# Two-layer transformer backbone step with differential attention, gMLP and Fourier branches

A Trainium2 kernel in Tile, and a series of changes to it. Each change is traced through the code, then its result is given.

The kernel runs two layers over 1152 tokens, eight sample tiles and one prompt tile of 128 rows each. `start` computes layer 0's scale and shift on the tensor engine while it loads and normalizes the nine input tiles, and `make_h_pair` transposes them through PSUM, applies scale and shift, and splits them into high and low `F32R` parts in `Hc`. In each layer `attention` runs as a generator over heads and query tiles, and two `Stream` objects interleave projections, gMLP and Fourier inputs, the layer's gate and the next modulation with it by a running budget. Then follow the Fourier branch, the output projection, the residual and the closing normalization. Buffers come from tagged pools with one to four slots per tag, and the semaphores follow from the tracked reads and writes of each tile.

## The inputs

The reference program's inputs, by name, type and shape:

~~~text
x_prompt: float32 [1, 128, 1024]
x_sample: float32 [1, 1024, 1024]
c: float32 [1, 1024]
cache_k: float32 [1, 2, 4, 128, 128]
cache_v: float32 [1, 2, 4, 128, 128]
c_ctx: float32 [1024]
w_ada: float32 [2, 1024, 3072]
b_ada: float32 [2, 3072]
w_in: float32 [2, 1024, 3328]
w_out: float32 [2, 1024, 1024]
lam_q1: float32 [2, 64]
lam_k1: float32 [2, 64]
lam_q2: float32 [2, 64]
lam_k2: float32 [2, 64]
subln_w: float32 [2, 128]
fourier_w: float32 [2, 4, 64, 64]
gmlp_ws: float32 [2, 4, 128, 128]
gmlp_bs: float32 [2, 4, 128]
ln_g: float32 [2, 1024]
ln_b: float32 [2, 1024]
~~~

## The kernel

This version passes the check below. Parts that the changes do not touch are left out, as marked.

~~~python
import math
from contextlib import ExitStack
import numpy as np
import concourse.bass as bass
import concourse.tile as tile
from concourse import mybir
from concourse._compat import with_exitstack
F32 = mybir.dt.float32
F32R = mybir.dt.float32r
AF = mybir.ActivationFunctionType
ALU = mybir.AluOpType
AX = mybir.AxisListType
D = 1024
L = 2
H = 4
SEQ_S = 1024
SEQ_P = 128
NT = 9
TOK = 1152
CH = 384
KT = 8
ALPHA = (2.0 * L) ** 0.25
LN_EPS = 1e-5
RMS_EPS = 1e-5
LAM_INIT = [0.8 - 0.6 * math.exp(-0.3 * l) for l in range(L)]
SWAP = [k ^ 16 for k in range(32)]
PACE = 2
SHARE = [1, 1, 1, 1]
EARLY, LATE = 200, 0
MODS_POOL = (1, 5)
MHEAD = 2
MFILL = 500
START_X = (1, 2, 0, 1, 1, 1, 1, 2)
START_W = (0, 0, 1, 2, 0, 0, 0, 0)
H_POOL = ()
AFF = 3
NACT = ()
NEARLY = 6
FILL = [1500, 1500, 1700, 3000]
U_Q, U_K, U_V, U_G, U_F, U_GF, U_U, U_VM, U_GM = 0, 4, 8, 12, 16, 18, 20, 22, 24
X_TAGS = {"wr": ("wraw", "woraw", "wada", "tabr", "mr", "ba"), "z": ("zz", "sh", "gt", "vT", "gmt", "gmg", "fot", "vs", "bd", "pqp", "ws", "kc", "vc", "Pp", "modacc"), "Q": ("Q", "bdr", "wsr", "h32"),
          "sq": ("sq", "wft", "dftp", "msq", "bds", "cb")}
X_BUFS = {"wr": 2, "z": 3, "Q": 2, "sq": 3, "X": 2}
X_TAGS = {n: t for t, names in X_TAGS.items() for n in names}
def f(ap):
    return ap.bitcast(F32)
@with_exitstack
def backbone_step(ctx, tc, xs, xp, cT, w_ada, b_ada, w_in, w_out, ckT, cv, lamv, wf, wsT, bsT,
                  ln_g, ln_b, cst, rope, dft, y_s, y_p, new_k, new_v):
    nc = tc.nc
    pe, dve, act, pool, sp = nc.tensor, nc.vector, nc.scalar, nc.gpsimd, nc.sync
    cp = ctx.enter_context(tc.tile_pool(name="cp", bufs=1))
    hp = ctx.enter_context(tc.tile_pool(name="hp", bufs=1))
    wp = ctx.enter_context(tc.tile_pool(name="wp", bufs=3))
    bp = ctx.enter_context(tc.tile_pool(name="bp", bufs=1))
    st = ctx.enter_context(tc.tile_pool(name="st", bufs=4))
    ps = ctx.enter_context(tc.tile_pool(name="ps", bufs=1, space=bass.MemoryType.PSUM))
    dr = ctx.enter_context(tc.tile_pool(name="dr", bufs=1, space=bass.MemoryType.DRAM))
    def psS(shape=(128, 3, 512), name="S"):
        return ps.tile(list(shape), F32, name=name, tag="S", bufs=2)
    def psM(shape=(128, 512), name="mm"):
        return ps.tile(list(shape), F32, name=name, tag="mm", bufs=2)
    def tW(shape, name="w", dt=F32R):
        return wp.tile(list(shape), dt, name=name, tag="W", bufs=3)
    def tX(shape, name="x", dt=F32):
        tag = X_TAGS.get(name, "X")
        return wp.tile(list(shape), dt, name=name, tag=tag, bufs=X_BUFS[tag])
    def tB(tag, shape, name, dt=F32R):
        return bp.tile(list(shape), dt, name=name, tag=tag, bufs=2)
    def tR(shape=(128, TOK), name="r", dt=F32):
        return bp.tile(list(shape), dt, name=name, tag="R", bufs=3)
    def tP(shape=(128, TOK), name="p", dt=F32):
        return bp.tile(list(shape), dt, name=name, tag="P", bufs=3)
    def tA(shape=(128, 2, NT, 256), name="a", dt=F32R):
        return bp.tile(list(shape), dt, name=name, tag="A", bufs=1)
    def small(shape, name, bufs=3, dt=F32):
        return st.tile(list(shape), dt, name=name, tag=name, bufs=bufs)
    cs = cp.tile([128, 256], F32, name="cs")
    sp.dma_start(cs, cst[:, 0:256])
    ident, onesm = cs[:, 0:128], cs[:, 128:256]
    rp = cp.tile([128, 2, SEQ_S], F32, name="rp")
    epsr = cp.tile([128, 1], F32, name="epsr")
    halfn = cp.tile([128, 1], F32, name="halfn")
    dve.memset(epsr, RMS_EPS)
    dve.memset(halfn, -0.5)
    sel2 = cp.tile([128, 2, 2], F32, name="sel2")
    dve.memset(sel2, 0.0)
    for c in range(2):
        dve.memset(sel2[:, c, c:c + 1], 1.0)
    csil = cp.tile([128, KT, 2], F32, name="csil")
    cb = tX([128, 34], "cb")
    modT = [cp.tile([128, 2, KT, 2], F32, name=f"modT{l}") for l in range(L)]
    gate_d = dr.tile([L, 2, D], F32, name="gate_d")
    x1_d = [dr.tile([128, D], F32, name=f"x1_{t}") for t in range(NT)]
    mix_d = [dr.tile([128, NT, 6, 128], F32, name=f"mix_{l}") for l in range(L)]
    neglam = cp.tile([128, L], F32, name="neglam")
    subs = cp.tile([128, L], F32, name="subs")
    def silu_c():
        sp.dma_start(cb, cT)
        c_in = cb[:, 0:16]
        e = tX([128, KT * 2], "gt")
        t = act.activation(e, c_in, AF.Tanh, scale=0.5)
        with tc.issue_after(t.ins):
            act.preload_act_table_set("natural_log_exp_and_others")
        dve.tensor_scalar(e, e, 0.5, 0.5, op0=ALU.mult, op1=ALU.add)
        c2 = csil.rearrange("p k c -> p (k c)")
        dve.tensor_tensor(c2, c_in, e, op=ALU.mult)
    def small_consts():
        lt = tB("K", [128, 512], "lamt", F32)
        sp.dma_start(lt, lamv.partition_broadcast(128))
        pr = tB("V", [128, 256], "lamp", F32)
        dve.tensor_tensor(pr, lt[:, 0:256], lt[:, 256:512], op=ALU.mult)
        s = tX([128, 4], "gt")
        dve.tensor_reduce(s, pr.rearrange("p (a d) -> p a d", a=4), axis=AX.X, op=ALU.add)
        act.activation(s, s, AF.Exp)
        for l in range(L):
            dve.scalar_tensor_tensor(neglam[:, l:l + 1], s[:, L + l:L + l + 1], -LAM_INIT[l], s[:, l:l + 1],
                                     op0=ALU.add, op1=ALU.subtract)
            dve.tensor_scalar(subs[:, l:l + 1], cb[:, 32 + l:33 + l], -0.5 * (1.0 - LAM_INIT[l]), None, op0=ALU.mult)
    def mods_bias(l, part):
        ba = tX([2, D], "ba")
        sp.dma_start(ba, b_ada[l, part * D:(part + 1) * D].partition_broadcast(2))
        return ba
    def mods_finish(l, part, acc, ba):
        for n in range(2):
            dve.tensor_tensor(ba[:, n * 512:(n + 1) * 512], acc[n], ba[:, n * 512:(n + 1) * 512], op=ALU.add)
        if part == 2:
            sp.dma_start(gate_d[l], ba)
            return
        pt = psM((128, KT, 2), "modt")
        for kt in range(KT):
            pe.transpose(pt[:, kt, :], ba[:, kt * 128:(kt + 1) * 128], ident[0:2, 0:2])
        if part == 1:
            dve.tensor_scalar(modT[l][:, 1], pt, 1.0, None, op0=ALU.add)
        else:
            dve.tensor_copy(modT[l][:, 0], pt)
    def mods(l, part):
        acc = [tX([128, D], "macc") for _ in range(2)]
        for kt in range(KT):
            w = tX([128, D], "wada")
            sp.dma_start(w, w_ada[l, kt * 128:(kt + 1) * 128, part * D:(part + 1) * D])
            for c in range(2):
                k = csil[:, kt, c:c + 1]
                if kt == 0:
                    dve.tensor_scalar(acc[c], w, k, None, op0=ALU.mult)
                elif c == 1 and kt in MODS_POOL:
                    act.activation(w, w, AF.Copy, scale=k)
                    pool.tensor_tensor(acc[c], acc[c], w, op=ALU.add)
                else:
                    dve.scalar_tensor_tensor(acc[c], w, k, acc[c], op0=ALU.mult, op1=ALU.add)
            yield 1000
        ba = mods_bias(l, part)
        mres = psS((2, 2, 512), "mres")
        for n in range(2):
            for c in range(2):
                pe.matmul(mres[:, n], lhsT=sel2[:, c], rhs=acc[c][:, n * 512:(n + 1) * 512], start=c == 0, stop=c == 1)
        mods_finish(l, part, [mres[:, n] for n in range(2)], ba)
        yield 1000
    def norm_stats(src):
        bs = small([128, 2, 6], "bns")
        for i in range(2):
            dve.bn_stats(bs[:, i], src[:, i * 512:(i + 1) * 512])
        mv = small([128, 2], "mv")
        dve.bn_aggr(mv, bs)
        rs = small([128, 2], "rs")
        dve.tensor_scalar(rs[:, 0:1], mv[:, 1:2], LN_EPS, None, op0=ALU.add)
        pool.tensor_tensor(rs[:, 1:2], rs[:, 0:1], halfn, op=ALU.pow)
        return mv[:, 0:1], rs[:, 1:2]
    def normalize(dst, src, on_act=False):
        mu, rstd = norm_stats(src)
        if on_act:
            nb = small([128, 1], "nb")
            dve.scalar_tensor_tensor(nb, mu, -1.0, rstd, op0=ALU.mult, op1=ALU.mult)
            act.activation(dst, src, AF.Identity, bias=nb, scale=rstd)
        else:
            dve.tensor_scalar(dst, src, mu, rstd, op0=ALU.subtract, op1=ALU.mult)
    def load_x0(t):
        if t in (5, 6, 8):
            xn = tX((128, D), "x0") if t == 5 else tB("K" if t == 6 else "V", (128, D), "x0", F32)
        else:
            xn = (tR if t % 2 else tP)((128, D), "x0")
        sp.dma_start(xn, xp if t == 8 else xs[t * 128:(t + 1) * 128])
        return xn
    Hc = {}
    def new_h():
        for c in range(3):
            Hc[c] = hp.tile([128, 2, KT, CH], F32R, name=f"H{c}", tag=f"H{c}", bufs=1)
    def make_h(l, t, xn):
        cnd = 1 if t == 8 else 0
        c, o = t // 3, (t % 3) * 128
        for half in range(2):
            ks = slice(half * 4, half * 4 + 4)
            h32 = tX([128, 4, 128], "h32")
            pt = psS((128, 4, 128), "xt")
            for j in range(4):
                kt = half * 4 + j
                pe.transpose(pt[:, j, :], xn[:, kt * 128:(kt + 1) * 128], ident)
            for j in range(4):
                kt = half * 4 + j
                sc, sh = modT[l][:, 1, kt, cnd:cnd + 1], modT[l][:, 0, kt, cnd:cnd + 1]
                if half == 0 or l:
                    act.activation(h32[:, j], pt[:, j], AF.Identity, bias=sh, scale=sc)
                else:
                    dve.tensor_scalar(h32[:, j], pt[:, j], sc, sh, op0=ALU.mult, op1=ALU.add)
            hi, lo = Hc[c][:, 0, ks, o:o + 128], Hc[c][:, 1, ks, o:o + 128]
            act.activation(hi, h32, AF.Copy)
            pool.tensor_tensor(lo, h32, f(hi), op=ALU.subtract)
    def make_h_pair(l, c, kp, xs3):
        h32 = tX([128, 2, CH], "h32")
        if c == 1 and kp % 2 == 0:
            pts = [psM((128, CH), "xt") for _ in range(2)]
        else:
            pt = psS((128, 2, 512), "xt")
            pts = [pt[:, 0, :CH], pt[:, 1, :CH]]
        for j in range(2):
            kt = 2 * kp + j
            pt = pts[j]
            for i, xn in enumerate(xs3):
                pe.transpose(pt[:, i * 128:(i + 1) * 128], xn[:, kt * 128:(kt + 1) * 128], ident)
            for cnd, sl in ((0, slice(0, 256 if c == 2 else CH)), (1, slice(256, CH))):
                if cnd == 0 or c == 2:
                    sc, sh = modT[l][:, 1, kt, cnd:cnd + 1], modT[l][:, 0, kt, cnd:cnd + 1]
                    if j and c >= AFF:
                        dve.tensor_scalar(h32[:, j, sl], pt[:, sl], sc, sh, op0=ALU.mult, op1=ALU.add)
                    else:
                        act.activation(h32[:, j, sl], pt[:, sl], AF.Identity, bias=sh, scale=sc)
        ks = slice(2 * kp, 2 * kp + 2)
        hi, lo = Hc[c][:, 0, ks], Hc[c][:, 1, ks]
        act.activation(hi, h32, AF.Copy)
        (pool if c * 4 + kp in H_POOL else dve).tensor_tensor(lo, h32, f(hi), op=ALU.subtract)
    def start(proj):
        raw = [hp.tile([128, 3, KT, 256], F32, name="wa", tag=f"H{c}", bufs=1) for c in (1, 2)]
        raw.append(tA((128, 2, KT, 256), "wa", F32))
        raw = [r[:, i] for r in raw for i in range(r.shape[1])]
        xn = []
        Hc[0] = hp.tile([128, 2, KT, CH], F32R, name="H0", tag="H0", bufs=1)
        z = psS(name="z")
        def project(q):
            for kt in (2 * q, 2 * q + 1):
                for i in range(3):
                    for n, (a, b) in enumerate(((0, 0), (0, 1), (1, 0))):
                        pe.matmul(z[:, i, :CH], lhsT=proj.w[i][:, a, kt, :], rhs=Hc[0][:, b, kt, :],
                                  start=kt == 0 and n == 0, stop=kt == KT - 1 and n == 2)
        for q in range(4):
            cols = slice(q * 256, q * 256 + 256)
            for part in (1, 0):
                b = 2 * q + 1 - part
                w = raw[b]
                sp.dma_start(w, w_ada[0, :, part * D + q * 256:part * D + q * 256 + 256].rearrange("(k p) n -> p k n", p=128))
                if b == 3:
                    small_consts()
                for _ in range(START_X[b]):
                    xn.append(load_x0(len(xn)))
                    if len(xn) <= NEARLY:
                        normalize(xn[-1], xn[-1], on_act=len(xn) in NACT)
                for _ in range(START_W[b]):
                    proj.load_to(proj.loaded, "wraw2" if proj.loaded else "wraw")
                acc = psM((2, 256), "macc")
                for kt in range(KT):
                    pe.matmul(acc, lhsT=csil[:, kt, :], rhs=w[:, kt], start=kt == 0, stop=kt == KT - 1)
                sb = tX([2, 256], "modacc")
                act.activation(sb, acc, AF.Copy)
                pt = psM((128, 2, 2), "modt")
                for j in range(2):
                    pe.transpose(pt[:, j], sb[:, j * 128:(j + 1) * 128], ident[0:2, 0:2])
                bias = cb[:, 16 + part * KT + 2 * q:18 + part * KT + 2 * q].unsqueeze(2).to_broadcast([128, 2, 2])
                dve.scalar_tensor_tensor(modT[0][:, part, 2 * q:2 * q + 2], pt, float(part), bias,
                                         op0=ALU.add, op1=ALU.add)
            make_h_pair(0, 0, q, xn[:3])
            if q:
                project(q - 1)
                proj.units[q - 1].begin()
        project(3)
        sp.dma_start(rp, rope)
        for c in (1, 2):
            Hc[c] = hp.tile([128, 2, KT, CH], F32R, name=f"H{c}", tag=f"H{c}", bufs=1)
        late = []
        for i in range(NEARLY, 6):
            normalize(xn[i], xn[i], on_act=i + 1 in NACT)
        for kp in range(4):
            make_h_pair(0, 1, kp, xn[3:6])
            if kp < 3:
                late.append(proj.units[kp].chunk(0, z[:, kp, :CH]))
        for g in late:
            if g:
                g()
        for _ in proj.gen(range(0, 3), together=True, chunks=(1,)):
            pass
        for i in range(max(NEARLY, 6), 9):
            normalize(xn[i], xn[i], on_act=i + 1 in NACT)
        for kp in range(4):
            make_h_pair(0, 2, kp, xn[6:9])
    def load_unit(l, u, hi, lo, eng=pool, name="wraw"):
        raw = tX([128, KT, 128], name)
        sp.dma_start(raw, w_in[l, u].rearrange("p (k m) -> p k m", k=KT))
        act.activation(hi, raw, AF.Copy)
        eng.tensor_tensor(lo, raw, f(hi), op=ALU.subtract)
    def load_w128(l, u, name="wraw"):
        w = tW([128, 2, KT, 128], "w128")
        load_unit(l, u, w[:, 0], w[:, 1], name=name)
        return w
    def load_w256(l, u):
        whi, wlo = tW([128, KT, 256], "whi"), tW([128, KT, 256], "wlo")
        for j in range(2):
            load_unit(l, u + j, whi[:, :, j * 128:(j + 1) * 128], wlo[:, :, j * 128:(j + 1) * 128], dve if j else pool)
        return whi, wlo
    def mm_dims(w, c, late=None):
        z = psM((128, CH), "z")
        n = 0
        for kt in range(KT):
            for a, b in ((0, 0), (0, 1), (1, 0)):
                pe.matmul(z, lhsT=w[:, a, kt, :], rhs=Hc[c][:, b, kt, :], start=n == 0, stop=n == 23)
                n += 1
            if kt == 3 and late:
                late()
            yield 486
        return z
    def mm_tok(w, ts):
        z = psM((128, len(ts), 256), "zt")
        for i, t in enumerate(ts):
            c, o = t // 3, (t % 3) * 128
            n = 0
            for kt in range(KT):
                for a in range(2):
                    pe.matmul(z[:, i, :], lhsT=Hc[c][:, a, kt, o:o + 128],
                              rhs=w[0][:, kt, :], start=n == 0, stop=False)
                    n += 1
                yield 218
            for kt in range(KT):
                pe.matmul(z[:, i, :], lhsT=Hc[c][:, 0, kt, o:o + 128],
                          rhs=w[1][:, kt, :], start=False, stop=kt == KT - 1)
                if kt % 2:
                    yield 218
        return z
    def silu_to(dst, z, tmp):
        act.activation(tmp, z, AF.Exp, scale=-1.0)
        act.activation(tmp, tmp, AF.Ln, bias=1.0)
        act.activation(tmp, tmp, AF.Exp, scale=-1.0)
        dve.tensor_tensor(dst, z, tmp, op=ALU.mult)
    def rotate(z, c, scale, dst, prompt):
# ... lines 341 to 350 left out
        dst = zz[:, :n] if dst is None else dst[:, sl]
        dve.tensor_tensor(dst, zz[:, :n], sh[:, :n], op=ALU.add)
        return dst
    def split_k(K, sl, src):
        for m, a, b in ((0, 0, 64), (1, 64, 0)):
            act.activation(K[a:a + 64, m, sl], src[a:a + 64], AF.Copy)
            pool.tensor_tensor(K[b:b + 64, m, sl], src[a:a + 64], f(K[a:a + 64, m, sl]), op=ALU.subtract)
    res = {}
    class KUnit:
        def __init__(self, l, h):
            self.u = (l, U_K + h)
            self.l, self.h = l, h
        def begin(self):
            K = self.K = tB("K", [128, 2, TOK], "K")
            kp = self.kp = small([128, 128], "kp", 2)
            kc = tX([128, 128], "kc")
            sp.dma_start(kc, ckT[self.l, self.h])
            split_k(K, slice(SEQ_S, TOK), kc)
            res["k", self.l, self.h] = K, kp
        def chunk(self, c, z):
            r = rotate(z, c, 1.0, None, self.kp)
            split_k(self.K, slice(c * CH, c * CH + r.shape[1]), r)
            if c == 2:
                sp.dma_start(new_k[self.l, self.h], self.kp)
    class QUnit:
        def __init__(self, l, h):
            self.u = (l, U_Q + h)
            self.key = ("q", l, h)
        def begin(self):
            self.r, self.p = tR(name="qr"), small([128, 128], "qp", 2)
            res[self.key] = self.r, self.p
        def chunk(self, c, z):
            rotate(z, c, 0.125, self.r, self.p)
    class VUnit:
        def __init__(self, l, h):
            self.u = (l, U_V + h)
            self.l, self.h = l, h
        def begin(self):
            V = self.V = tB("V", [128, 2, NT, 128], "V")
            self.vp = small([128, 128], "vp", 2)
            vc = tX([128, 128], "vc")
            sp.dma_start(vc, cv[self.l, self.h])
            act.activation(V[:, 0, 8], vc, AF.Copy)
            pool.tensor_tensor(V[:, 1, 8], vc, f(V[:, 0, 8]), op=ALU.subtract)
            res["v", self.l, self.h] = V, self.vp
        def chunk(self, c, z):
            vT = tX([128, CH], "vT")
            act.activation(vT, z, AF.Copy)
            return lambda: self.turn(c, vT)
        def turn(self, c, vT):
            V = self.V
            pt = psM((128, 3, 128), "vt")
            for j in range(3):
                pe.transpose(pt[:, j], vT[:, j * 128:(j + 1) * 128], ident)
            n = 3 if c < 2 else 2
            sl = slice(3 * c, 3 * c + n)
            act.activation(V[:, 0, sl], pt[:, :n], AF.Copy)
            if c == 2:
                act.activation(self.vp, pt[:, 2], AF.Copy)
                sp.dma_start(new_v[self.l, self.h], self.vp)
            dve.tensor_tensor(V[:, 1, sl], pt[:, :n], f(V[:, 0, sl]), op=ALU.subtract)
    class GUnit:
        def __init__(self, l, u, key):
            self.u = (l, u)
            self.key = key
        def begin(self):
            self.gs = res[self.key] = tR(name="gs")
        def chunk(self, c, z):
            silu_to(self.gs[:, c * CH:(c + 1) * CH], z, tX([128, CH], "gt"))
    finished = set()
    class Units:
        def __init__(self, units):
            self.units, self.w, self.loaded = units, {}, 0
        def load_to(self, i, name="wraw"):
            while self.loaded <= min(i, len(self.units) - 1):
                self.w[self.loaded] = load_w128(*self.units[self.loaded].u, name)
                self.loaded += 1
# ... lines 428 to 448 left out
        def __init__(self, *gens):
            self.gens, self.debt = list(gens), 0.0
        def fill(self, ns):
            self.debt += ns
            while self.gens and self.debt > 0:
                try:
                    self.debt -= next(self.gens[0])
                except StopIteration:
                    self.gens.pop(0)
            if not self.gens:
                self.debt = 0.0
        def until(self, *units):
            while self.gens and not finished.issuperset(units):
                self.debt = 0.0
                self.fill(1)
        def drain(self):
            self.fill(float("inf"))
            self.debt = 0.0
    def softmax_diff(l, p1, p2, zz, name):
        rz = small([128, 2], "rz")
        dve.reciprocal(rz, zz)
        pool.tensor_scalar(p2, p2, rz[:, 1:2], neglam[:, l:l + 1], op0=ALU.mult, op1=ALU.mult)
        return dve.scalar_tensor_tensor(p1, p1, rz[:, 0:1], p2, op0=ALU.mult, op1=ALU.add)
    def square_o(o, n):
        sq = tX([128, 256], "sq")
        act.activation(sq[:, :n], o, AF.Square)
        return sq
    def finish_o(l, o, ms, sq, n, gs, sl):
        pe.matmul(ms, lhsT=onesm, rhs=sq[:, :n], start=True, stop=True)
        dve.scalar_tensor_tensor(gs[:, sl], o, subs[:, l:l + 1], gs[:, sl], op0=ALU.mult, op1=ALU.mult)
        m = tX([128, 256], "msq")[:, :n]
        act.activation(m, ms, AF.Identity, bias=epsr)
        act.activation(sq[:, :n], m, AF.Ln)
        act.activation(sq[:, :n], sq[:, :n], AF.Exp, scale=-0.5)
        pool.tensor_tensor(m, m, sq[:, :n], op=ALU.mult)
        pool.tensor_tensor(m, m, sq[:, :n], op=ALU.mult)
        pool.tensor_tensor(gs[:, sl], gs[:, sl], sq[:, :n], op=ALU.mult)
        dve.scalar_tensor_tensor(gs[:, sl], m, 3.0, gs[:, sl], op0=ALU.subtract, op1=ALU.mult)
    class Head:
        def __init__(self, l, h):
            self.l, self.h = l, h
            (self.K, self.kp), (self.qr, self.qp) = (res.pop((n, l, h)) for n in "kq")
        def begin_values(self):
            (self.V, self.vp), self.gs = (res.pop((n, self.l, self.h)) for n in "vg")
        def pack(self, p):
            qr, qs = self.qr, slice(p * 256, p * 256 + 256)
            Q = self.Q = tX([128, 3, 256], "Q", F32R)
            act.activation(Q[0:64, 0], qr[0:64, qs], AF.Copy)
            act.activation(Q[64:128, 0], qr[0:64, qs], AF.Copy)
            act.activation(Q[64:128, 1], qr[64:128, qs], AF.Copy)
            act.activation(Q[0:64, 1], qr[64:128, qs], AF.Copy)
            pool.tensor_tensor(Q[0:64, 2], qr[0:64, qs], f(Q[0:64, 0]), op=ALU.subtract)
            pool.tensor_tensor(Q[64:128, 2], qr[64:128, qs], f(Q[64:128, 1]), op=ALU.subtract)
            return Q
        def score(self, Q, i, m, zz):
            S, K = psS(), self.K
# ... lines 505 to 514 left out
            P = tP(name="P")
# ... lines 516 to 518 left out
        def transpose(self, i, a):
            if i % 2 == 0:
                self.A = tA()
            T = psS((128, 3, 4, 128), "T")
            ql = slice((i % 2) * 128, (i % 2) * 128 + 128)
            for kt in range(NT):
                pe.transpose(T[:, kt // 3, kt % 3, :], a[:, kt * 128:(kt + 1) * 128], ident)
            hi = self.A[:, 0, :, ql].rearrange("p (c k) q -> p c k q", c=3)
            lo = self.A[:, 1, :, ql].rearrange("p (c k) q -> p c k q", c=3)
            act.activation(hi, T[:, :, 0:3], AF.Copy)
            dve.tensor_tensor(lo, T[:, :, 0:3], f(hi), op=ALU.subtract)
        def values(self, p):
            pv = psS((128, 2, 256), "pv")
            for kt in range(NT):
                for e, (a, b) in enumerate(((0, 0), (0, 1), (1, 0))):
                    pe.matmul(pv[:, 0, :], lhsT=self.V[:, a, kt, :], rhs=self.A[:, b, kt, :],
                              start=kt == 0 and e == 0, stop=kt == 8 and e == 2)
            sq = square_o(pv[:, 0], 256)
            return lambda: finish_o(self.l, pv[:, 0], pv[:, 1], sq, 256, self.gs, slice(p * 256, (p + 1) * 256))
        def store(self):
            sp.dma_start(mix_d[self.l][:, :, self.h, :], self.gs.rearrange("p (t k) -> p t k", t=NT))
        def prompt(self):
# ... lines 541 to 543 left out
            P = tX([128, 2, 128], "Pp")
            for m in range(2):
                S = psM((128, 128), "sp")
# ... lines 547 to 563 left out
    def attention(l, fill):
        hd = Qn = None
        turn = None
        done = None
        side = Stream()
        for n in range(8 * H + 2):
            h, i = min(n // 8, H - 1), n % 8
            if n < 8 * H:
                if i == 0:
                    fill.until((l, U_K + h), (l, U_Q + h), (l, U_V + h))
                    hd = Head(l, h)
                    Qn = hd.pack(0)
                if i % 2 == 0:
                    Q = Qn
                zz = small([128, 2], "zz2", 4)
                with tc.high_priority(offset=EARLY):
                    p1 = hd.score(Q, i, 0, zz)
                with tc.high_priority(offset=EARLY):
                    side.fill(1)
                yield h, 0
                with tc.high_priority(offset=EARLY):
                    p2 = hd.score(Q, i, 1, zz)
                if i % 2 == 0 and i < 6:
                    Qn = hd.pack(i // 2 + 1)
                with tc.high_priority(offset=EARLY):
                    side.fill(1)
                yield h, 1
            if done:
                if done[1] == 0:
                    fill.until((l, U_G + done[0].h))
                    done[0].begin_values()
                with tc.high_priority(offset=EARLY):
                    finish = done[0].values(done[1])
                with tc.high_priority(offset=EARLY):
                    side.fill(1)
                yield h, 2
                with tc.high_priority(offset=EARLY):
                    finish()
                if done[1] == 0:
                    side.gens.append(done[0].prompt())
                if done[1] == 3:
                    with tc.high_priority(offset=EARLY):
                        side.drain()
                    done[0].store()
                done = None
            if turn:
                th, ti, ta = turn
                with tc.high_priority(offset=EARLY):
                    th.transpose(ti, ta)
                if ti % 2 == 1:
                    done = th, ti // 2
                turn = None
                with tc.high_priority(offset=EARLY):
                    side.fill(1)
                yield h, 3
            if n < 8 * H:
                with tc.high_priority(offset=EARLY):
                    softmax_diff(l, p1, p2, zz, "s")
                turn = hd, i, p1
    TG = [[0, 1], [2, 3], [4, 5], [6, 7], [8]]
# ... lines 624 to 657 left out
    def local_f(l):
        ff = [tX((128, 4, 256), "ff") for _ in range(2)]
        fp = small([128, 1, 256], "fp", 1)
        res["f", l] = ff, fp
        w = load_w256(l, U_F)
        for ts in TG:
            z = yield from mm_tok(w, ts)
            t = ts[0] % 4
            act.activation(fp if ts[0] == 8 else ff[ts[0] // 4][:, t:t + 2], z, AF.Copy)
    def local_gmlp(l):
# ... lines 668 to 671 left out
        for j in range(2):
# ... lines 673 to 695 left out
            yield 1000
    def split(hi, lo, src, eng=None):
        act.activation(hi, src, AF.Copy)
        (eng or pool).tensor_tensor(lo, src, f(hi), op=ALU.subtract)
    def fourier_weights(l, j):
# ... lines 701 to 705 left out
        bds = tX([128, 2, 128], "bds")
        sp.dma_start(bds, cst[:, 256:512].rearrange("p (q k) -> p q k", q=2))
        for q in range(2):
            pe.matmul(pw[:, q], lhsT=bds[:, q], rhs=wt, start=True, stop=True)
        for g in range(2):
            r = slice(64 * g, 64 * g + 64)
            dve.tensor_copy(bd[r, :, 64 * g:64 * g + 64], pw[r])
        bdr = tX([128, 2, 2, 128], "bdr", F32R)
        split(bdr[:, 0], bdr[:, 1], bd)
        return bdr
    def fourier_tables(l, eo, tab):
        for hf in range(2):
            raw = tX((128, 2, 512), "tabr")
            sp.dma_start(raw, dft[eo, hf].rearrange("p (a n) -> p a n", a=2))
            sl = slice(2 * hf, 2 * hf + 2)
            split(tab[0][:, sl], tab[1][:, sl], raw, dve if hf else pool)
    PASSES = ((0, 0), (0, 1), (1, 0))
    def local_fourier(l):
        gsf = [res.pop(("gf", l, j)) for j in range(2)]
        ff, fp = res.pop(("f", l))
        tab = {1: (tB("K", [128, 4, 512], "tabk"), tB("V", [128, 4, 512], "tabv"))}
        fourier_tables(l, 1, tab[1])
        yield 0
        bdr, fo = [], []
        for j in range(2):
            cj = slice(j * 128, (j + 1) * 128)
            w = tW((128, 4, 4, 128), "fo")
            fo.append(w)
            for eo, op in ((1, ALU.subtract), (0, ALU.add)):
                t = tX((128, 4, 128), "fot")
                dve.tensor_tensor(t, ff[0][:, :, cj], ff[1][:, :, cj], op=op)
                split(w[:, 2 * eo], w[:, 2 * eo + 1], t)
            yield 0
        ta = tA((128, 2, 4, 512), "taba")
        tab[0] = ta[:, 0], ta[:, 1]
        fourier_tables(l, 0, tab[0])
        dftp = tX((128, 256), "dftp")
        sp.dma_start(dftp, cst[:, 512:768])
        for j in range(2):
            cj = slice(j * 128, (j + 1) * 128)
            bdr = fourier_weights(l, j)
            w = fo[j]
            PQ = tW((128, 2, 2, 2, 256), "PQ")
            F = res["F", l, j] = tR(name="F")
            sp_ = psS((128, 256), "dftp")
            pe.matmul(sp_, lhsT=fp[:, 0, cj], rhs=dftp, start=True, stop=True)
            pq = tX((128, 2, 256), "pqp", F32R)
            act.activation(pq[:, 0], sp_, AF.Copy)
            dve.tensor_tensor(pq[:, 1], sp_, f(pq[:, 0]), op=ALU.subtract)
            yield 500
            e512 = small([128, 2, 2], "e512", 2, F32R)
            for eo in (1, 0):
                s = psM((128, 2, 256), "dft")
                n = 0
                for lt in range(4):
                    for a, b in PASSES:
                        pe.matmul(s, lhsT=w[:, 2 * eo + a, lt, :], rhs=tab[eo][b][:, lt, :],
                                  start=n == 0, stop=n == 11)
                        n += 1
                    yield 650
                act.activation(PQ[:, 0, :, eo, :], s, AF.Copy)
                dve.tensor_tensor(PQ[:, 1, :, eo, :], s, f(PQ[:, 0, :, eo, :]), op=ALU.subtract)
            for b in range(2):
                dve.tensor_copy(e512[:, b], f(PQ[:, b, 1, 0, 0:1]).to_broadcast([128, 2]))
                dve.memset(f(PQ[:, b, 1, 0, 0:1]), 0.0)
            uv = psS((128, 3, 512), "uv")
            for n, (a, b) in enumerate(PASSES):
                pe.matmul(uv[:, 2, 128:130], lhsT=bdr[:, a, 0], rhs=e512[:, b], start=n == 0, stop=n == 2)
            for q in range(2):
                for n, (a, b) in enumerate(PASSES):
                    pe.matmul(uv[:, q], lhsT=bdr[:, a, q], rhs=PQ[:, b, q], start=n == 0, stop=n == 2)
            n = 0
            for q in range(2):
                for a, b in PASSES:
                    pe.matmul(uv[:, 2, 0:128], lhsT=bdr[:, a, q], rhs=pq[:, b, q * 128:(q + 1) * 128],
                              start=n == 0, stop=n == 5)
                    n += 1
            yield 2500
            U = uv[:, 0].rearrange("p (e k) -> p e k", e=2)
# ... lines 785 to 787 left out
            act.activation(F[:, SEQ_S:], uv[:, 2, 0:128], AF.Copy)
            dve.tensor_tensor(F[:, 0:512].rearrange("p (k e) -> p e k", e=2), U, vs, op=ALU.add)
            dve.tensor_tensor(F[:, 1022:513:-2], U[:, 0, 1:], vs[:, 0, 1:], op=ALU.subtract)
            dve.tensor_tensor(F[:, 1023:512:-2], U[:, 1], vs[:, 1], op=ALU.subtract)
            (pool if j == 0 else dve).tensor_tensor(F, F, gsf[j], op=ALU.mult)
    def load_w_out(l):
        wo = {}
        def load(kt, hi, lo):
            raw = tX((128, D), "woraw")
            sp.dma_start(raw, w_out[l, kt * 128:(kt + 1) * 128, :])
            split(hi, lo, raw, dve if kt % 2 else pool)
            wo[kt] = hi, lo
        for kt, tg in ((0, "V"), (1, "K")):
            t = tB(tg, [128, 2, D], "wob")
            load(kt, t[:, 0], t[:, 1])
            yield 0
        yield "proj"
        h2 = hp.tile([128, 6, D], F32R, name="wo2", tag="H2", bufs=1)
# ... lines 806 to 808 left out
        yield "fourier"
        t = tB("V", [128, 2, D], "wob")
        load(7, t[:, 0], t[:, 1])
        ta = tA((128, 4, D), "woa")
# ... lines 813 to 815 left out
    MIX = (0, 1, 2, 3, 6, 7, 4, 5)
    def out_proj(l, wo):
        gate = tR((128, D), "gate")
        ln = tB("K", [128, 2, D], "ln", F32)
        lng, lnb = ln[:, 0], ln[:, 1]
        sp.dma_start(gate, gate_d[l, 0:1, :].partition_broadcast(128))
        sp.dma_start(lng, ln_g[l:l + 1].partition_broadcast(128))
        sp.dma_start(lnb, ln_b[l:l + 1].partition_broadcast(128))
        F = [res.pop(("F", l, j)) for j in range(2)]
        if l + 1 < L:
            new_h()
        for t in (0, 1, 2, 3, 4, 5, 8, 6, 7):
# ... lines 828 to 830 left out
            sp.dma_start(x, x1_d[t] if l else (xp if t == 8 else xs[t * 128:(t + 1) * 128]))
            mx = tW((128, 2, KT, 128), "mx")
            split(mx[:, 0, 0:6], mx[:, 1, 0:6], mr, dve if t == 8 else pool)
            for j in range(2):
                split(mx[:, 0, 6 + j], mx[:, 1, 6 + j], F[j][:, t * 128:(t + 1) * 128])
            r = tX((128, D), "rr")
            for n in range(2):
                z = psM((128, 512), "y")
                ns = slice(n * 512, (n + 1) * 512)
                i = 0
                for k, kt in enumerate(MIX):
                    for a, b in PASSES:
                        pe.matmul(z, lhsT=mx[:, a, k, :], rhs=wo[kt][b][:, ns], start=i == 0, stop=i == 23)
                        i += 1
                dve.tensor_tensor(r[:, ns], z, gate[:, ns], op=ALU.mult)
                dve.scalar_tensor_tensor(r[:, ns], x[:, ns], ALPHA, r[:, ns], op0=ALU.mult, op1=ALU.add)
            if t in (5, 8):
                c = 1 if t == 5 else 0
                sp.dma_start(gate, gate_d[l, c:c + 1, :].partition_broadcast(128))
            normalize(r, r, on_act=True)
            pool.tensor_tensor(r, r, lng, op=ALU.mult)
            dve.tensor_tensor(r, r, lnb, op=ALU.add)
            if l + 1 < L:
                sp.dma_start(x1_d[t], r)
                normalize(x, r, on_act=True)
                make_h(l + 1, t, x)
            else:
                sp.dma_start(y_p if t == 8 else y_s[t * 128:(t + 1) * 128], r)
    def projection(l):
        units = []
        for h in range(H):
            units += [KUnit(l, h), VUnit(l, h), QUnit(l, h), GUnit(l, U_G + h, ("g", l, h))]
        return Units(units)
    silu_c()
    proj = projection(0)
    start(proj)
    for l in range(L):
        if l:
            proj = projection(l)
        fill = Stream(proj.gen(range(0, 3), together=True, chunks=(0, 1, 2) if l else (2,)), proj.gen(range(3, 4 * H)),
                      local_vm(l), local_u(l), local_f(l))
        extra = [mods(l, 2)] + ([mods(l + 1, 0), mods(l + 1, 1)] if l + 1 < L else [])
        extra = Stream(*extra)
        with tc.manual_schedule(engines={mybir.EngineType.PE}):
            for n, (h, step) in enumerate(attention(l, fill)):
                fill.fill(FILL[h] * SHARE[step])
                if h >= MHEAD:
                    extra.fill(MFILL)
        extra.drain()
        fill.drain()
        wo = load_w_out(l)
        post = Stream(local_gmlp(l))
        fill.gens.append(Units([GUnit(l, U_GF + j, ("gf", l, j)) for j in range(2)]).gen(range(2)))
        fill.fill(1000)
        four = None
        while fill.gens:
            post.fill(700)
            fill.fill(1500)
        post.drain()
        four = Stream(local_fourier(l))
        four.drain()
        try:
            while True:
                next(wo)
        except StopIteration as e:
            wo = e.value
        out_proj(l, wo)
def _constants():
    g = np.arange
    cst = np.zeros((128, 768), np.float32)
    cst[:, 0:128] = np.eye(128)
# ... lines 902 to 930 left out
def kernel(**inputs):
# ... lines 932 to 935 left out
    arrays = {
        "xs": a["x_sample"][0],
        "xp": a["x_prompt"][0],
        "cT": np.concatenate([np.stack([a["c"][0], a["c_ctx"]], -1).reshape(KT, 128, 2).transpose(1, 0, 2)
                              .reshape(128, 16), a["b_ada"][0, :2 * D].reshape(16, 128).T, a["subln_w"].T], 1),
        "w_ada": a["w_ada"],
        "b_ada": a["b_ada"].reshape(L, 1, 3 * D)[:, 0],
        "w_in": a["w_in"].reshape(L, KT, 128, 26, 128).transpose(0, 3, 2, 1, 4).reshape(L, 26, 128, 1024),
        "w_out": a["w_out"],
        "ckT": a["cache_k"][0].transpose(0, 1, 3, 2),
# ... lines 946 to 959 left out
    args = [nc.dram_tensor(k, v.shape, mybir.dt.from_np(v.dtype), kind="ExternalInput").ap()
            for k, v in arrays.items()]
    args += [nc.dram_tensor(f"out_{k}_dram", s, F32, kind="ExternalOutput").ap() for k, s in outs.items()]
# ... lines 963 to 968 left out
~~~

## The check

Each version is built for the chip and then run in the instruction-level simulator with its race detector on. The run must end, and the outputs must be finite and agree with the reference within bounds. A version can fail by a data race (a PSUM bank conflict among them), a semaphore race, a deadlock, NaN or inf, wrong values, a read of memory that it has not written, or a refusal by the build. The simulator fills memory that was never written with NaN and refuses most reads of bytes that still belong to an earlier tile. Tile gives a tile its slot at its first write; tiles of one tag take their slots in the order in which the code first writes them, while other ready work may be reordered; a deadlock over slots is found when the kernel is built.

## Change 1, to the kernel above

~~~diff
--- before.py
+++ after.py
@@ -30,16 +30,17 @@
 MODS_POOL = (1, 5)
 MHEAD = 2
 MFILL = 500
-START_X = (1, 2, 0, 1, 1, 1, 1, 2)
+START_X = (1, 1, 1, 1, 1, 1, 1, 2)
 START_W = (0, 0, 1, 2, 0, 0, 0, 0)
 H_POOL = ()
 AFF = 3
 NACT = ()
 NEARLY = 6
+SPLIT = ()
 FILL = [1500, 1500, 1700, 3000]
 U_Q, U_K, U_V, U_G, U_F, U_GF, U_U, U_VM, U_GM = 0, 4, 8, 12, 16, 18, 20, 22, 24
 X_TAGS = {"wr": ("wraw", "woraw", "wada", "tabr", "mr", "ba"), "z": ("zz", "sh", "gt", "vT", "gmt", "gmg", "fot", "vs", "bd", "pqp", "ws", "kc", "vc", "Pp", "modacc"), "Q": ("Q", "bdr", "wsr", "h32"),
-          "sq": ("sq", "wft", "dftp", "msq", "bds", "cb")}
+          "sq": ("sq", "wft", "dftp", "msq", "bds", "cb", "cs4")}
 X_BUFS = {"wr": 2, "z": 3, "Q": 2, "sq": 3, "X": 2}
 X_TAGS = {n: t for t, names in X_TAGS.items() for n in names}
 def f(ap):
@@ -88,6 +89,7 @@
     for c in range(2):
         dve.memset(sel2[:, c, c:c + 1], 1.0)
     csil = cp.tile([128, KT, 2], F32, name="csil")
+    cs4 = tX([128, KT, 4], "cs4", F32R)
     cb = tX([128, 34], "cb")
     modT = [cp.tile([128, 2, KT, 2], F32, name=f"modT{l}") for l in range(L)]
     gate_d = dr.tile([L, 2, D], F32, name="gate_d")
@@ -105,6 +107,8 @@
         dve.tensor_scalar(e, e, 0.5, 0.5, op0=ALU.mult, op1=ALU.add)
         c2 = csil.rearrange("p k c -> p (k c)")
         dve.tensor_tensor(c2, c_in, e, op=ALU.mult)
+        dve.tensor_copy(cs4[:, :, 0:2], csil)
+        dve.tensor_tensor(cs4[:, :, 2:4], csil, f(cs4[:, :, 0:2]), op=ALU.subtract)
     def small_consts():
         lt = tB("K", [128, 512], "lamt", F32)
         sp.dma_start(lt, lamv.partition_broadcast(128))
@@ -255,17 +259,30 @@
                         normalize(xn[-1], xn[-1], on_act=len(xn) in NACT)
                 for _ in range(START_W[b]):
                     proj.load_to(proj.loaded, "wraw2" if proj.loaded else "wraw")
-                acc = psM((2, 256), "macc")
-                for kt in range(KT):
-                    pe.matmul(acc, lhsT=csil[:, kt, :], rhs=w[:, kt], start=kt == 0, stop=kt == KT - 1)
-                sb = tX([2, 256], "modacc")
+                n = 4 if b in SPLIT else 2
+                acc = psM((n, 256), "macc")
+                if b in SPLIT:
+                    for hf in range(2):
+                        hl = tB("KV"[hf], (128, 2, 4, 256), "was")
+                        split(hl[:, 0], hl[:, 1], w[:, 4 * hf:4 * hf + 4], dve)
+                        for e, m in ((0, 4), (1, 2)):
+                            for k in range(4):
+                                kt = 4 * hf + k
+                                pe.matmul(acc[0:m], lhsT=cs4[:, kt, 0:m], rhs=hl[:, e, k],
+                                          start=kt == e == 0, stop=e == 1 and kt == KT - 1)
+                else:
+                    for kt in range(KT):
+                        pe.matmul(acc, lhsT=csil[:, kt, :], rhs=w[:, kt], start=kt == 0, stop=kt == KT - 1)
+                sb = tX([n, 256], "modacc")
                 act.activation(sb, acc, AF.Copy)
-                pt = psM((128, 2, 2), "modt")
+                pt = psM((128, 2, n), "modt")
                 for j in range(2):
-                    pe.transpose(pt[:, j], sb[:, j * 128:(j + 1) * 128], ident[0:2, 0:2])
+                    pe.transpose(pt[:, j], sb[:, j * 128:(j + 1) * 128], ident[0:n, 0:n])
+                m = modT[0][:, part, 2 * q:2 * q + 2]
                 bias = cb[:, 16 + part * KT + 2 * q:18 + part * KT + 2 * q].unsqueeze(2).to_broadcast([128, 2, 2])
-                dve.scalar_tensor_tensor(modT[0][:, part, 2 * q:2 * q + 2], pt, float(part), bias,
-                                         op0=ALU.add, op1=ALU.add)
+                dve.scalar_tensor_tensor(m, pt[:, :, 0:2], float(part), bias, op0=ALU.add, op1=ALU.add)
+                if n == 4:
+                    dve.tensor_tensor(m, m, pt[:, :, 2:4], op=ALU.add)
             make_h_pair(0, 0, q, xn[:3])
             if q:
                 project(q - 1)
~~~

The change spreads the `load_x0` calls in `START_X` differently, adds a `cs4` tile under tag `sq` that `silu_c` fills, and adds a split-precision path that the empty `SPLIT` leaves unused. Two things are to be checked: whether `xn[:3]` holds three loaded tiles at the first `make_h_pair(0, 0, q, xn[:3])`, and whether `cs4` and `cb` share the three `sq` slots without blocking a later tile.

`b = 2 * q + 1 - part` takes the values 0 and 1 while `q` is 0, and the first two entries of `START_X` are 1 and 1. `xn` holds two tiles when `make_h_pair(0, 0, q, xn[:3])` is first called, and the slice returns two without complaint. For `c == 0` the PSUM tile is `pt = psS((128, 2, 512), "xt")`, and the loop `for i, xn in enumerate(xs3)` transposes into columns 0 to 255 of each half. The activation then reads `pt[:, sl]` with `sl` equal to `slice(0, CH)`, columns 0 to 383. The last 128 columns have no writer.

In tag `sq`, `sp.dma_start(cb, cT)` is the first write, and `cb` is read until the `bias` at `b == 7`. `cs4` follows, and with `SPLIT = ()` its last reader is the subtraction in `silu_c`. Its slot returns there, two of three stay open, and nothing blocks.

The fault is the read of the unwritten columns. On a chip their leftovers would enter tokens 256 to 383 of `Hc[0]`.

Verdict: it reads memory that it has not written, or goes out of bounds.

Result: the version read memory that it had not written, or went out of bounds.

~~~text
RuntimeError: Attempt to read data for psum tensor xt_173 (id: 6) accessed memory that's partially uninitialized
~~~

## Change 2, to the kernel above

~~~diff
--- before.py
+++ after.py
@@ -28,9 +28,9 @@
 SHARE = [1, 1, 1, 1]
 EARLY, LATE = 200, 0
 MODS_POOL = (1, 5)
-MHEAD = 2
-MFILL = 500
-START_X = (1, 2, 0, 1, 1, 1, 1, 2)
+MSTART = 0
+MFILL = 300
+START_X = (1, 1, 1, 0, 1, 1, 1, 3)
 START_W = (0, 0, 1, 2, 0, 0, 0, 0)
 H_POOL = ()
 AFF = 3
@@ -39,7 +39,7 @@
 FILL = [1500, 1500, 1700, 3000]
 U_Q, U_K, U_V, U_G, U_F, U_GF, U_U, U_VM, U_GM = 0, 4, 8, 12, 16, 18, 20, 22, 24
 X_TAGS = {"wr": ("wraw", "woraw", "wada", "tabr", "mr", "ba"), "z": ("zz", "sh", "gt", "vT", "gmt", "gmg", "fot", "vs", "bd", "pqp", "ws", "kc", "vc", "Pp", "modacc"), "Q": ("Q", "bdr", "wsr", "h32"),
-          "sq": ("sq", "wft", "dftp", "msq", "bds", "cb")}
+          "sq": ("sq", "wft", "dftp", "msq", "bds", "cb", "cs4")}
 X_BUFS = {"wr": 2, "z": 3, "Q": 2, "sq": 3, "X": 2}
 X_TAGS = {n: t for t, names in X_TAGS.items() for n in names}
 def f(ap):
@@ -247,7 +247,7 @@
                 b = 2 * q + 1 - part
                 w = raw[b]
                 sp.dma_start(w, w_ada[0, :, part * D + q * 256:part * D + q * 256 + 256].rearrange("(k p) n -> p k n", p=128))
-                if b == 3:
+                if b == 1:
                     small_consts()
                 for _ in range(START_X[b]):
                     xn.append(load_x0(len(xn)))
@@ -874,7 +874,7 @@
         with tc.manual_schedule(engines={mybir.EngineType.PE}):
             for n, (h, step) in enumerate(attention(l, fill)):
                 fill.fill(FILL[h] * SHARE[step])
-                if h >= MHEAD:
+                if n >= MSTART:
                     extra.fill(MFILL)
         extra.drain()
         fill.drain()
~~~

The change redistributes the `load_x0` calls in `START_X`, calls `small_consts` at `b == 1`, starts the `extra` stream at the first attention step with a smaller `MFILL`, and lists an unused name, `cs4`. Two things are to be checked: whether `xn[:3]` holds three loaded tiles at every `make_h_pair(0, 0, q, xn[:3])`, and whether the earlier `macc` tiles of `mods` always get their `X` slots.

At `q == 0` the loop runs `b` equal to 0 and 1, and `START_X = (1, 1, 1, 0, 1, 1, 1, 3)` loads one tile in each. The third tile is loaded at `b == 2`, after the first `make_h_pair`; the calls for `q` from 1 to 3 do see three. In that first call `xs3` has two entries, so `pe.transpose(pt[:, i * 128:(i + 1) * 128], ...)` fills columns 0 to 255. With `c == 0` the slice for `cnd == 0` is `slice(0, CH)`, and `act.activation` reads columns 0 to 383 of the `xt` tile. Columns 256 to 383 are read without ever being written, already for `j == 0`.

A `mods` writes its two `macc` tiles first at `kt == 0`, and their last readers are the `mres` matmuls of the same `mods`. Those read `sel2` and `acc` only, so a pair gives both `X` slots back without waiting for the next `mods`. `local_f`, which takes the `ff` tiles, stands last in `fill`.

All of that belongs to `attention` and likely leaves no circle over the `X` slots, which would be found when the kernel is built; the unwritten PSUM columns are read in `start`.

Verdict: it reads memory that it has not written, or goes out of bounds.

Result: the version read memory that it had not written, or went out of bounds.

~~~text
RuntimeError: Attempt to read data for psum tensor xt_181 (id: 6) accessed memory that's partially uninitialized
~~~

## Change 3, to the kernel above

~~~diff
--- before.py
+++ after.py
@@ -30,6 +30,7 @@
 MODS_POOL = (1, 5)
 MHEAD = 2
 MFILL = 500
+TAIL = 4
 START_X = (1, 2, 0, 1, 1, 1, 1, 2)
 START_W = (0, 0, 1, 2, 0, 0, 0, 0)
 H_POOL = ()
@@ -156,10 +157,10 @@
                 pe.matmul(mres[:, n], lhsT=sel2[:, c], rhs=acc[c][:, n * 512:(n + 1) * 512], start=c == 0, stop=c == 1)
         mods_finish(l, part, [mres[:, n] for n in range(2)], ba)
         yield 1000
-    def norm_stats(src):
-        bs = small([128, 2, 6], "bns")
-        for i in range(2):
-            dve.bn_stats(bs[:, i], src[:, i * 512:(i + 1) * 512])
+    def norm_stats(src, parts=2):
+        bs = small([128, 4, 6], "bns", 2)[:, :parts]
+        for i in range(parts):
+            dve.bn_stats(bs[:, i], src[:, i * D // parts:(i + 1) * D // parts])
         mv = small([128, 2], "mv")
         dve.bn_aggr(mv, bs)
         rs = small([128, 2], "rs")
~~~

The change gives `norm_stats` a `parts` argument with default 2, takes its statistics from a slice of a larger `bns` tile with two buffers instead of three, and adds an unused constant `TAIL`. Two things are to be checked: whether `bn_aggr` reads only groups of `bs` that `bn_stats` has written, together covering the row once, and whether the resized `bns` tag fits in SBUF and rotates safely through two slots.

`norm_stats` is called as `norm_stats(src)`, so `parts` is 2 and `bs` is groups 0 and 1 of a `[128, 4, 6]` tile. The loop `for i in range(parts)` writes both: `i * D // parts` gives 0 and 512, and the upper ends are 512 and 1024. The two `bn_stats` cover the 1024 columns of the row once. `dve.bn_aggr(mv, bs)` takes the slice, not the whole tile, so the unwritten groups 2 and 3 are never read.

A slot of the old shape is 2 * 6 * 4 = 48 bytes per partition, padded to 64, and three make 192. The new slot is 4 * 6 * 4 = 96 bytes, already a multiple of 32, and two make 192. The tag takes no more room.

A `bns` tile is written by two `bn_stats` and last read by the `bn_aggr` of the same call; the function returns slices of `mv` and `rs` only. The third call's first `bn_stats` waits for the first call's `bn_aggr`, which precedes it in the code and needs no later `bns` tile. Two slots rotate without a circle.

Verdict: it passes the check.

Result: the version passed the check.

## Change 4, to the kernel above

~~~diff
--- before.py
+++ after.py
@@ -28,9 +28,9 @@
 SHARE = [1, 1, 1, 1]
 EARLY, LATE = 200, 0
 MODS_POOL = (1, 5)
-MHEAD = 2
-MFILL = 500
-START_X = (1, 2, 0, 1, 1, 1, 1, 2)
+MSTART = 0
+MFILL = 300
+START_X = (1, 1, 1, 0, 1, 1, 1, 3)
 START_W = (0, 0, 1, 2, 0, 0, 0, 0)
 H_POOL = ()
 AFF = 3
@@ -39,7 +39,7 @@
 FILL = [1500, 1500, 1700, 3000]
 U_Q, U_K, U_V, U_G, U_F, U_GF, U_U, U_VM, U_GM = 0, 4, 8, 12, 16, 18, 20, 22, 24
 X_TAGS = {"wr": ("wraw", "woraw", "wada", "tabr", "mr", "ba"), "z": ("zz", "sh", "gt", "vT", "gmt", "gmg", "fot", "vs", "bd", "pqp", "ws", "kc", "vc", "Pp", "modacc"), "Q": ("Q", "bdr", "wsr", "h32"),
-          "sq": ("sq", "wft", "dftp", "msq", "bds", "cb")}
+          "sq": ("sq", "wft", "dftp", "msq", "bds", "cb", "cs4")}
 X_BUFS = {"wr": 2, "z": 3, "Q": 2, "sq": 3, "X": 2}
 X_TAGS = {n: t for t, names in X_TAGS.items() for n in names}
 def f(ap):
@@ -874,7 +874,7 @@
         with tc.manual_schedule(engines={mybir.EngineType.PE}):
             for n, (h, step) in enumerate(attention(l, fill)):
                 fill.fill(FILL[h] * SHARE[step])
-                if h >= MHEAD:
+                if n >= MSTART:
                     extra.fill(MFILL)
         extra.drain()
         fill.drain()
~~~

The change redistributes the `load_x0` calls in `START_X`, starts the `extra` stream of `mods` at the first attention step with `MFILL` at 300, and lists an unused name, `cs4`, under tag `sq`. Two things are to be checked: whether the `macc` tiles of `mods` always get `X` slots beside the `ff` tiles, and whether each `make_h_pair(0, 0, q, xn[:3])` receives three loaded tiles.

A `mods` first writes its two `macc` tiles at `kt == 0` and last reads them in its own `mres` matmuls. It draws nine yields of 1000 against 300 a step, so layer 0's third pair starts at draw 19, on step 61, in head 2. `local_f` is last in `fill`, behind 13 units of three chunks, each chunk eight yields of 486: 151,632. Sixty-one steps add less than 61 * 1700 = 103,700, and `fill.until` pulls the stream at most to the end of head 2's `QUnit`, 93,312 in, with seven steps to follow. Layer 1 has one pair, begun on step 1. Every `macc` precedes the layer's `ff` and gets its slot.

Before `attention`, `start` runs `b` equal to 0 and 1 for `q == 0`, and `START_X` loads one tile in each. `xn[:3]` then has two entries. The transposes write columns 0 to 255 of each half of `psS((128, 2, 512), "xt")`, while `act.activation(h32[:, j, sl], pt[:, sl], ...)` takes `slice(0, CH)`, columns 0 to 383. The third tile is loaded only at `b == 2`, so 128 columns of PSUM are read unwritten.

Verdict: it reads memory that it has not written, or goes out of bounds.

Result: the version read memory that it had not written, or went out of bounds.

~~~text
RuntimeError: Attempt to read data for psum tensor xt_170 (id: 6) accessed memory that's partially uninitialized
~~~
